# A change to a kernel

A Trainium2 kernel in raw Bass. Each change is traced through the code before it is run; then its result is given, and at the end why.

## The inputs

From the reference program:

~~~python
D_MODEL = 1024
BATCH = 1
SEQ = 128
DEPTH = 2
DEC_BATCH = 1
DEC_SEQ = 256
PAST_LEN = 128
GRID_W = 64
N_EVEN = (DEPTH + 1) // 2
N_ODD = DEPTH // 2
EPS = 1e-6
GLA_HEADS = 4
GLA_DK = D_MODEL // 16
GLA_DV = D_MODEL // 8
GLA_RANK = 16
GLA_CHUNK = 64
GLA_GATE_TAU = 16.0
GMLP_GROUPS = 4
GMLP_DIM = D_MODEL // 8
GMLP_CHUNK = 128
ATT_HEADS = 8
ATT_KV_HEADS = 2
HEAD_DIM = D_MODEL // ATT_HEADS
Q_BLOCK = 128
ROPE_THETA = 10000.0
MOE_GROUPS = 4
MOE_PER_GROUP = 8
N_EXPERTS = MOE_GROUPS * MOE_PER_GROUP
MOE_TOPK = 2
D_EXPERT = D_MODEL // 4
GLA_QK_W = GLA_HEADS * GLA_DK
GLA_V_W = GLA_HEADS * GLA_DV
GMLP_W = GMLP_GROUPS * GMLP_DIM
EVEN_SPLITS = (GLA_QK_W, 2 * GLA_QK_W, 2 * GLA_QK_W + GLA_V_W, 2 * GLA_QK_W + 2 * GLA_V_W,
               2 * GLA_QK_W + 2 * GLA_V_W + GLA_RANK, 2 * GLA_QK_W + 2 * GLA_V_W + 2 * GLA_RANK,
               2 * GLA_QK_W + 2 * GLA_V_W + 2 * GLA_RANK + GMLP_W)
EVEN_MIX = GLA_V_W + GMLP_W
ATT_Q_W = ATT_HEADS * HEAD_DIM
~~~

The reference program's inputs, by name, type and shape:

~~~text
x_prompt: float32 [1, 128, 1024]
x_sample: float32 [1, 256, 1024]
state_gla: float32 [1, 1, 2, 4, 64, 128]
cache_k: float32 [1, 1, 128, 2, 128]
cache_v: float32 [1, 1, 128, 2, 128]
c: float32 [1, 1024]
c_ctx: float32 [1024]
w_mod: float32 [2, 1024, 6144]
b_mod: float32 [2, 6144]
norm1_g: float32 [2, 1024]
norm2_g: float32 [2, 1024]
w_in_even: float32 [1, 1024, 2592]
w_gate_up: float32 [1, 2, 16, 256]
b_gate_up: float32 [1, 2, 256]
gla_norm_g: float32 [1, 128]
w_spatial: float32 [1, 4, 128, 128]
b_spatial: float32 [1, 4, 128]
w_out_even: float32 [1, 1024, 1024]
w_in_odd: float32 [1, 1024, 1536]
q_norm_g: float32 [1, 128]
k_norm_g: float32 [1, 128]
w_out_odd: float32 [1, 1024, 1024]
w_router_group: float32 [2, 1024, 4]
b_router_group: float32 [2, 4]
w_router_expert: float32 [2, 1024, 32]
b_router_expert: float32 [2, 32]
w_exp_gate: float32 [2, 32, 1024, 256]
w_exp_up: float32 [2, 32, 1024, 256]
w_exp_down: float32 [2, 32, 256, 1024]
final_norm_g: float32 [1024]
~~~

## The kernel

This version passes the check below. Parts that the changes do not touch are left out, as marked.

~~~python
from contextlib import ExitStack
import numpy as np
import concourse.bass as bass
from concourse import mybir
P = 128
D = 1024
KC = D // P
NB = 3
T = NB * P
EPS = 1e-6
COLS = 512
RING = 6
# ... lines 13 to 17 left out
ATT_HEADS, KV_HEADS, HD = 8, 2, 128
N_EXP, PER_GROUP, MOE_GROUPS = 32, 8, 4
F_EXP = D // 4
PAIRS = N_EXP // 2
# ... lines 22 to 31 left out
U32 = mybir.dt.uint32
# ... lines 33 to 35 left out
def shape_constants():
# ... lines 37 to 53 left out
    ang = np.concatenate([row, col], axis=-1)
    rope = np.stack([np.cos(ang), np.sin(ang)], axis=1).astype(np.float32)
    rope = np.ascontiguousarray(rope.reshape(2, P, 2, HD // 2).transpose(1, 0, 2, 3))
    return {
# ... lines 58 to 63 left out
        "k_dest": np.broadcast_to(1.0 + i[:, None, None] + (T * np.arange(2))[None, :, None] + (P * np.arange(NB))[None, None, :],
# ... lines 65 to 80 left out
MOD_BANKS = {"even": (4, 4), "gate": (7, 7), "norm_1": (4, 5), "router": (4, 5), "places": (4, 5), "norm_2": (2, 3), "attention": (2, 3), "norm_3": (6, 7)}
# ... lines 82 to 90 left out
def weight_chunks():
    def of(group):
        return [("mod", 2 * i + half) for i in mods(group) for half in range(2)]
    first = of("front") + [("even_in", 0), ("even_in", 1)]
    even = iter(of("even"))
    for step in EVEN_PLAN:
        if step == "part":
            first += [next(even), next(even)]
        elif step in ("g0", "vg0", "u0"):
            first.append(("even_in", {"g0": 2, "vg0": 3, "u0": 4}[step]))
    first += of("gate") + [("even_out", n) for n in range(2)] + of("norm_1") + of("router") + of("places")
    second = of("norm_2") + [("odd_in", n) for n in range(3)] + of("attention") + [("odd_out", n) for n in range(2)] + of("norm_3")
    return first, second
FIRST, SECOND = weight_chunks()
# ... lines 105 to 117 left out
def build(nc, d, outs):
    ctx = ExitStack()
    sems = {}
    def S(name):
        if name not in sems:
            sems[name] = ctx.enter_context(nc.semaphore(name))
        return sems[name]
    address = {}
    def sb(name, cols, dt=F32, parts=P):
        address[name] = (nc.sbuf_base + 31) // 32 * 32
        return ctx.enter_context(nc.sbuf_tensor(name, [parts, cols], dt))
    with ctx:
        ring = sb("ring", RING * 4096)
        x_t = sb("x", NB * D)
        h_t = sb("h", NB * D)
        ht_t = sb("ht", KC * T)
        gs_t = sb("shift_scale", 4 * D)
        gt_t = sb("gate_rows", 2 * D)
        ar = sb("arena", 11264)
        ident = sb("ident", P)
        before = sb("before", P)
        iota = sb("iota", P)
        masks = sb("masks", len(LEVELS) * P, U8)
        ones = sb("ones", P)
        pick = sb("pick", 4 + 2 * 32)
        mod_bias = sb("mod_bias", COLS, F32R, parts=64)
        pick_bias = sb("pick_bias", 2 * 32, F32R, parts=64)
        cond_t = sb("cond_silu", KC * 34)
        small = sb("small", 272)
# ... lines 147 to 153 stand in the diff
        GS = gs_t[:, :].rearrange("p (a s n) -> p a s n", a=2, s=2)
        GT = gt_t[:, :].rearrange("p (s n) -> p s n", s=2)
        RC = ring[:, :].rearrange("p (r k n) -> p r k n", r=RING, k=KC)
        RG = ring[:, :].rearrange("p (r e k n) -> p r e k n", r=RING, e=2, k=KC)
        RD = ring[:, :].rearrange("p (r e k n) -> p r e k n", r=RING, e=2, k=2)
        RS = ring[:, :].rearrange("p (r e n) -> p r e n", r=RING, e=2)
        def bank(b):
            return psum[:, b, :]
        def rounded(name, base, col, cols):
            t = nc.alloc_sbuf_tensor_at(name, [P, cols], F32R, offset=address[base] + 4 * col)
            return t[:, :]
        class View:
            def __init__(self, base):
                self.at, self.base = 0, base
            def __call__(self, cols, pattern=None, parts=P, **sizes):
                v = self.base[0:parts, self.at:self.at + cols]
                self.at += cols
# ... lines 171 to 179 left out
        q_ms, q_rs, q_rt = ([sm(12), sm(12), sm(6)] for _ in range(3))
# ... lines 181 to 183 left out
        mod_part = [vm(COLS) for _ in range(2)]
        front_row = [vm(COLS, parts=4) for _ in range(FRONT)]
        ve = View(ar)
        QK = ve(4 * T, "p (c t) -> p c t", c=4)
        BF = ve(2 * T, "p (c t) -> p c t", c=2)
        BB = ve(2 * T, "p (c t) -> p c t", c=2)
# ... lines 190 to 199 left out
        EX = [H[:, :, :].rearrange("p b n -> p (b n)")[:, i * 1536:(i + 1) * 1536].rearrange("p (c t) -> p c t", c=4) for i in range(2)]
        MASKS_F32 = SG.rearrange("p b n -> p (b n)")[:, 0:len(LEVELS) * P]
        vz = View(gs_t)
        Z = vz(4 * T, "p (c t) -> p c t", c=4)
        EZ = vz(4 * T, "p (c t) -> p c t", c=4)
        AT = vz(T, parts=32)
# ... lines 206 to 229 left out
        QT = H[:, :, :].rearrange("p b n -> p (b n)").rearrange("p (h t) -> p h t", h=8)
        vg_ = View(gs_t)
        PR = [PR0.rearrange("p (h n) -> p h n", h=4), vg_(1536, "p (h n) -> p h n", h=4)]
        PT = vg_(1536, "p (k n) -> p k n", k=3)
        OT = HT
# ... lines 235 to 247 stand in the diff
        g_tmp = vx(12, "p (b n) -> p b n", b=NB)
        e_mask = vx(NB * 32, "p (b n) -> p b n", b=NB)
        top_v = vx(NB * 8, "p (b n) -> p b n", b=NB)
        top_i = vx(NB * 8, "p (b n) -> p b n", b=NB)
        top_f = vx(NB * 2, "p (b n) -> p b n", b=NB)
        gates = vx(6, "p (j b) -> p j b", j=2)
        oh = [vx(NB * 32, "p (b n) -> p b n", b=NB) for _ in range(2)]
        oh_sum = vx(NB * 32, "p (b n) -> p b n", b=NB)
        cnt = vx(NB * 32, "p (b n) -> p b n", b=NB)
        pos = vx(6, "p (j b) -> p j b", j=2)
        i_a = vx(6)
        passed = vx(6 * (MAX_ROUNDS - 1), "p (i k) -> p i k", i=6)
# ... lines 260 to 273 stand in the diff
            if name == "mod":
                l, part = MODS[n // 2]
                c = 2 * part + n % 2
                return d["w_mod"][l].rearrange("(p k) n -> p k n", k=KC)[:, :, c * COLS:(c + 1) * COLS]
            if name == "even_in":
# ... lines 279 to 288 left out
        def rounds_of(eng, l):
            eng.wait_ge(S("rounds_ready"), l + 1)
            return eng.value_load(rounds[0:1, 0:1].bitcast(U32), min_val=0, max_val=MAX_ROUNDS - 1) + 1
# ... lines 292 to 307 left out
        def _(sp):
            def load_chunk(j):
                sp.dma_start(RC[:, slot_of(j)], col_src(j)).then_inc(S(f"chunk_in_{slot_of(j)}"), 16)
            def load_experts(l, a, first_expert, slot):
                w = d[("w_exp_gate", "w_exp_up", "w_exp_down")[a]][l].rearrange("e (p k) n -> p e (k n)", p=P)
                sp.dma_start(RS[:, slot], w[:, bass.ds(first_expert, 2), :]).then_inc(S(f"moe{l}_in_{slot}"), 16)
# ... lines 314 to 323 left out
            for j in range(1, len(FIRST)):
                if j == 4:
                    sp.dma_start(X[:, 0, :], d["x_prompt"][0]).then_inc(S("x_loaded"), 16)
                    sp.dma_start(X[:, 1:3, :], d["x_sample"][0].rearrange("(b p) n -> p b n", p=P)).then_inc(S("x_loaded"), 16)
# ... lines 328 to 330 left out
            def experts(l, before_first):
# ... lines 332 to 335 left out
                R = rounds_of(sp, l)
                with sp.Fori(1, R * (PAIRS // 2)) as i:
                    for u in range(2):
                        first_expert = sp.snap(((i * 2 + u) % PAIRS) * 2)
# ... lines 340 to 342 left out
                        sp.sem_inc(S("slots_freed"), 1)
# ... lines 344 to 346 left out
                        sp.sem_inc(S("slots_freed"), 1)
                        load_experts(l, 2, first_expert, 3 * u + 2)
                return R
            R = experts(0, lambda slot: used_up(sp, last_in(slot, len(FIRST))))
            sp.wait_ge(S("moe0_gate_up"), R * PAIRS - 1)
            for j in range(2):
                load_chunk(len(FIRST) + j)
            sp.wait_ge(S("moe0_down"), R * (2 * PAIRS) - 2)
            load_chunk(len(FIRST) + 2)
            sp.wait_ge(S("moe0_gate_up"), R * PAIRS)
            for j in range(3, 5):
                load_chunk(len(FIRST) + j)
            sp.wait_ge(S("moe0_down"), R * (2 * PAIRS))
# ... lines 360 to 365 left out
        def _(pool):
# ... lines 367 to 375 left out
            load(iota[:, :], d["k_iota"])
# ... lines 377 to 409 left out
            def store_rest(group):
                for i in mods(group):
                    pool.wait_ge(S("rest_row_ready"), i - FRONT + 1)
                    _, rows, gains = rest_buffers(i)
# ... lines 414 to 430 left out
            def experts(l):
# ... lines 432 to 436 left out
                pool.wait_ge(S("x_updated"), NB * u)
# ... lines 438 to 441 left out
                def M(name):
                    return S(f"moe{l}_{name}")
                def column(field, q, static):
                    return tab[:, field:field + 1, q:q + 1] if static else tab[:, field:field + 1, bass.ds(q, 1)]
                def one(v):
                    return v.rearrange("p (f o) -> p f o", o=1)
                def gather(q, v, static=False):
                    pool.tensor_copy(one(from_row[v][:, 0:1].bitcast(U32)), column(0, q, static)).then_inc(M("row_looked_up"), 1)
                    pool.wait_ge(M("row_looked_up"), q + 1)
                    pool.indirect_dma_start(XS[v], None, h_rows[l], bass.IndirectOffsetOnAxis(ap=from_row[v][:, 0:1].bitcast(U32), axis=0),
                                            bounds_check=T - 1, oob_is_err=False).then_inc(M(f"gathered_{v}"), 16)
# ... lines 453 to 474 stand in the diff
                    pool.wait_ge(M(f"gathered_{v}"), R * 128 + 16)
            experts(0)
            store_rest("norm_2")
            pool.wait_ge(S("x_updated"), NB * 2)
            load(CK, d["cache_k"][0, 0].rearrange("t g n -> t (g n)"), "odd_small")
            load(CV, d["cache_v"][0, 0].rearrange("t g n -> t (g n)"), "odd_small")
            load(ROPE, d["k_rope"], "odd_small")
            load(GQ, d["q_norm_g"][0].rearrange("(o n) -> o n", o=1).broadcast_to([P, P]), "odd_small")
# ... lines 483 to 494 left out
            load(GS[:, 0, 0, :], d["final_norm_g"].rearrange("(o n) -> o n", o=1).broadcast_to([P, D]), "rows_in")
            for b in range(NB):
                pool.wait_ge(S("h_ready"), NB * 4 + b + 1)
                dst = outs["y_prompt"][0] if b == 0 else outs["y_sample"][0, (b - 1) * P:b * P]
                pool.dma_start(dst, H[:, b, :]).then_inc(S("stored"), 16)
            pool.wait_ge(S("stored"), 16 * 9)
        @block.tensor
        def _(pe):
# ... lines 503 to 506 left out
            def turn(b, ready, count):
                pe.wait_ge(S(ready), count)
                for half in range(2):
                    for kk in range(4):
                        t = pe.transpose(psum[:, 2 * b + half, kk * P:(kk + 1) * P], H[:, b, 4 * half + kk:D:KC], ident[:, :])
# ... lines 512 to 515 left out
            def project(to, b, w, cols=COLS):
                for k in range(KC):
                    mm = pe.matmul(psum[:, to, 0:cols], HT[:, k, b * P:(b + 1) * P], w[:, k, :], start=(k == 0), stop=(k == KC - 1))
# ... lines 519 to 527 left out
            def mod_products(i):
                if i < FRONT:
                    to = i % 2
                    if i >= 2:
                        pe.wait_ge(S("mod_part_sb"), i - 1)
                else:
                    to, sum_bank = MOD_BANKS[group_of(i)]
                    pe.wait_ge(S("mod_part_sb"), i)
                    if (to == sum_bank or scaled(i - 1)) and i > FRONT:
                        pe.wait_ge(S("rest_row_ready"), i - FRONT)
                for half in range(2):
                    w = chunk("mod", 2 * i + half)
                    for r in range(2):
                        for j in range(4):
                            k = 4 * r + j
                            mm = pe.matmul(psum[32 * j:32 * j + 32, to, :], cond_silu[:, k, 2 - 2 * half:34 - 2 * half], w[:, k, :],
                                           start=(half == 0 and r == 0), stop=(half == 1 and r == 1))
                    mm.then_inc(S("mod_part_ps"), 1)
            def mod_sum(i):
# ... lines 547 to 550 left out
                if i < FRONT:
                    (to, gain_bank), parts = FRONT_BANKS[i], mod_part[i % 2]
                else:
                    gain_bank, to = MOD_BANKS[group_of(i)]
# ... lines 555 to 559 left out
                pe.matmul(psum[0:4, to, :], pick[:, 0:4], parts, start=True, stop=False)
                pe.matmul(psum[0:4, to, :], pick_bias[:, 2 * bias:2 * bias + 4], mod_bias[:, :], start=False, stop=True).then_inc(S("mod_sum_ps"), 1)
# ... lines 562 to 566 left out
            def spread(i):
                pe.wait_ge(S("front_row_ready"), i + 1)
                pe.wait_ge(S("consts"), 16 * 6)
                for r in range(4):
# ... lines 571 to 573 left out
                    pe.matmul(bank(6 + c % 2), ident[0:4, r:r + 1].broadcast_to([4, P]), front_row[i], start=True, stop=True).then_inc(S("spread_ps"), 1)
# ... lines 575 to 608 left out
            for j in range(4):
                pe.matmul(psum[:, j, 0:T], WGU[:, j * P:(j + 1) * P], AT[:, :], start=True, stop=True).then_inc(S("decay_ps"), 1)
# ... lines 611 to 653 left out
            for a in range(2):
                for j in range(2):
                    blk = j if a == 0 else 2 * j
                    for h in range(GLA_HEADS):
                        c, r = divmod(h, 2)
# ... lines 659 to 663 left out
            for b in range(NB):
                for h in range(GLA_HEADS):
                    c, r = divmod(h, 2)
                    to = psum[:, b, h * P:(h + 1) * P]
                    mm = pe.matmul(to, ATT[:, 6 * r + 2 * b + c, :], V[:, b, h * P:(h + 1) * P], start=True, stop=(b == 0))
                    if b > 0:
                        fwd = (S0 if b == 1 else S1)[:, 0, h, :]
                        bwd = (S1 if b == 1 else S0)[:, 1, h, :]
                        pe.matmul(to, E2[:, 0, c, (b - 1) * P:b * P], fwd, start=False, stop=False)
                        mm = pe.matmul(to, E2[:, 1, c, (b - 1) * P:b * P], bwd, start=False, stop=True)
                mm.then_inc(S("gla_out"), 1)
            pe.wait_ge(S("vg_normed"), 1)
            for g in range(GROUPS):
                pe.matmul(psum[:, 3 + g, 0:T], WST[:, g, :], VG[:, :, g * P:(g + 1) * P], start=True, stop=True).then_inc(S("spatial_ps"), 1)
# ... lines 678 to 682 left out
            def experts(l):
                u = 2 * l + 1
                def M(name):
                    return S(f"moe{l}_{name}")
# ... lines 687 to 713 left out
                for i in range(6):
                    mm = pe.matmul(psum[:, 6, 0:2 * PLACES], in_slot[:, i, :], in_pair[:, i], start=(i == 0), stop=(i == 5))
                mm.then_inc(S("table_ps"), 1)
                if l == 0:
                    mod_products(mods("places")[0])
                    mod_sum(mods("places")[0])
                def turn_rows(q, v, first=False):
                    pe.wait_ge(M(f"gathered_{v}"), 16 if first else (q - v) * 8 + 16)
                    for half in range(2):
# ... lines 723 to 728 stand in the diff
                    pe.wait_ge(M("x_sb"), q * 2 + 2)
                    if not first:
                        pe.wait_ge(M("hidden"), q)
                    for k in range(KC):
                        for e in range(2):
                            mm = pe.matmul(psum[64 * e:64 * e + 64, 2, :], XT[:, k, 64 * e:64 * e + 64], RG[:, 3 * v:3 * v + 2, e, k, :],
# ... lines 735 to 740 stand in the diff
                    for k in range(2):
                        t = pe.transpose(psum[:, 3, k * P:(k + 1) * P], HID[v][:, k:256:2], ident[:, :])
                    t.then_inc(M("hidden_ps"), 1)
                    pe.wait_ge(M("hidden_t"), q + 1)
                    pe.wait_ge(M(f"in_{3 * v + 2}"), landed(q, v))
# ... lines 746 to 752 stand in the diff
                                mm = pe.matmul(psum[64 * e:64 * e + 64, 4 + n, :], HTS[v][:, k, 64 * e:64 * e + 64],
                                               RD[:, 3 * v + 2, e, k, n * 512:(n + 1) * 512], start=(k == 0), stop=(k == 1))
                        mm.then_inc(M("down"), 1)
                def landed(q, v):
                    return (q - v) * 8 + 16
                turn_rows(0, 0, first=True)
                pair(0, 0, first=True)
                pair(1, 1)
                R = rounds_of(pe, l)
# ... lines 762 to 767 stand in the diff
            w = chunk("odd_in", 1)
            for b in range(NB):
                project(1 + b, b, w).then_inc(S("odd_in_ps"), 1)
            w = chunk("odd_in", 2)
            for i in range(6):
                part, b = divmod(i, 3)
# ... lines 774 to 777 left out
                cols = slice(256 * part, 256 * part + 256)
                project((4 + i) % 8, b, w[:, :, cols], 256).then_inc(S("odd_in_ps"), 1)
# ... lines 780 to 789 left out
            def turn_heads(to, b, cols, heads):
                for h in range(heads):
                    t = pe.transpose(to[:, h * P:(h + 1) * P], QKV[:, b, cols + h * P:cols + (h + 1) * P], ident[:, :])
                return t
            for half in range(2):
# ... lines 795 to 797 left out
                for b in range(NB):
                    turn_heads(bank(3 * half + b), b, 512 * half, 4).then_inc(S("q_turned"), 1)
            pe.wait_ge(S("k_t_ready"), 1)
            pe.wait_ge(S("qk_normed"), 3)
            for b in range(NB):
                t = turn_heads(psum[:, 6 + b // 2, (b % 2) * 256:(b % 2) * 256 + 256], b, D, KV_HEADS)
                if b >= 1:
                    t.then_inc(S("k_turned"), 1)
            def att_scores(i):
                b, g = divmod(i, 2)
# ... lines 808 to 824 left out
            def att_values(i):
                b, g = divmod(i, 2)
# ... lines 827 to 830 left out
                for kb in range(blocks):
# ... lines 832 to 835 left out
                    mm = pe.matmul(bank(7), vals, PT[:, kb, :], start=(kb == 0), stop=(kb == blocks - 1))
# ... lines 837 to 851 left out
        def att_out(act, i):
            b, g = divmod(i, 2)
            act.wait_ge(S("probs_t_used"), i + 1)
            act.copy(OT[:, 4 * g:4 * g + 4, b * P:(b + 1) * P], bank(7).rearrange("p (h t) -> p h t", h=4)).then_inc(S("att_out_ready"), 1)
        @block.scalar
        def _(act):
# ... lines 858 to 860 left out
            def norm_squares(u):
                if u == 0:
                    act.wait_ge(S("x_loaded"), 32)
                for b in range(NB):
                    if u > 0:
                        act.wait_ge(S("x_updated"), NB * (u - 1) + b + 1)
# ... lines 867 to 872 left out
            def mod_part_copy(i):
                act.wait_ge(S("mod_part_ps"), 2 * i + 2)
                act.copy(rest_buffers(i)[0], bank(MOD_BANKS[group_of(i)][0])).then_inc(S("mod_part_sb"), 1)
            def mod_row_copy(i):
                part_bank, sum_bank = MOD_BANKS[group_of(i)]
                _, rows, gains = rest_buffers(i)
# ... lines 879 to 888 left out
            def ht_copies(u, both=True):
                for b in range(NB):
                    for half in range(2 if both else 1):
                        act.wait_ge(S("turned"), 6 * TURNS.index(u) + 2 * b + half + 1)
                        act.copy(HT[:, 4 * half:4 * half + 4, b * P:(b + 1) * P],
                                 bank(2 * b + half).rearrange("p (k t) -> p k t", k=4)).then_inc(S(("ht_top", "ht_low")[half]), 1)
# ... lines 895 to 897 left out
            def spread_copies():
                for c in range(8):
                    part, half, stream = c // 4, c // 2 % 2, c % 2
                    act.wait_ge(S("spread_ps"), c + 1)
                    act.copy(GS[:, part, stream, half * COLS:(half + 1) * COLS], bank(6 + c % 2)).then_inc(S("spread_sb"), 1)
            for i in range(FRONT):
# ... lines 904 to 906 left out
                act.copy(mod_part[i % 2], bank(i % 2)).then_inc(S("mod_part_sb"), 1)
# ... lines 908 to 913 left out
            for c in range(2):
                act.wait_ge(S("qk_ps"), c + 1)
                act.mul(QK[:, c, :], psum[:, c, 0:T], GLA_DK ** -0.5).then_inc(S("qk_ready"), 1)
            act.wait_ge(S("decay_in_ps"), 1)
            act.copy(AT, psum[0:32, 4, 0:T]).then_inc(S("decay_in_ready"), 1)
            def evacuate(name, dst, b):
                act.wait_ge(S(f"{name}_ps"), b + 1)
                act.copy(dst[:, b, :], bank(5 + b)).then_inc(S(f"{name}_ready"), 1)
            evacuate("v", V, 0)
            act.wait_ge(S("z_abs"), 1)
            act.activation(EZ, EZ, ACT.Exp, scale=-1.0).then_inc(S("z_logs"), 1)
# ... lines 925 to 929 left out
            def level_exp(n):
                act.wait_ge(S("decays_ready"), n)
                act.activation(EX[(n - 1) % 2], EX[(n - 1) % 2], ACT.Exp, scale=1.0 / GLA_TAU).then_inc(S("decays_exp"), 1)
# ... lines 933 to 951 left out
            act.activation(E2[:, 0], BF[:, :, P:T], ACT.Exp, scale=1.0 / GLA_TAU)
            act.activation(E2[:, 1], BB[:, :, P:T], ACT.Exp, scale=1.0 / GLA_TAU)
            act.activation(E2[:, 2:4], E2[:, 2:4], ACT.Exp, scale=1.0 / GLA_TAU)
            act.activation(dec_f.rearrange("p (c o) -> p c o", o=1), BF[:, :, 2 * P - 1:2 * P], ACT.Exp, scale=1.0 / GLA_TAU)
            act.activation(dec_b.rearrange("p (c o) -> p c o", o=1), BB[:, :, 2 * P:2 * P + 1], ACT.Exp, scale=1.0 / GLA_TAU).then_inc(S("to_end_exp"), 1)
# ... lines 957 to 969 left out
            def experts(l):
                u = 2 * l + 1
                def M(name):
                    return S(f"moe{l}_{name}")
# ... lines 974 to 977 left out
                act.dma_start(h_rows[l].rearrange("(b p) n -> p b n", p=P), H).then_inc(S("h_stored"), 16)
                act.wait_ge(S("logits_ps"), l + 1)
                act.wait_ge(S("router_in"), 16 * 4 * (l + 1))
                act.activation(LT, psum[0:36, 6, 0:T], ACT.Identity, bias=BR).then_inc(S("logits_t"), 1)
# ... lines 982 to 987 left out
                def x_copies(q, first=False):
                    for half in range(2):
                        act.wait_ge(M("x_ps"), q * 2 + half + 1)
                        if not first and half == 0:
                            act.wait_ge(M("gate_up"), q)
                        act.copy(XT[:, 4 * half:4 * half + 4, :], bank(half).rearrange("p (k s) -> p k s", k=4)).then_inc(M("x_sb"), 1)
                def pair(q, v, first=False, second=False):
                    act.wait_ge(M("gate_up"), q + 1)
                    if not first and not second:
# ... lines 997 to 1008 stand in the diff
                R = rounds_of(act, l)
# ... lines 1010 to 1020 stand in the diff
            mod_copies(mods("norm_2")[1:])
            ht_copies(2)
            for i in range(12):
                act.wait_ge(S("odd_in_ps"), i + 1)
                if i < 6:
                    n, b = divmod(i, 3)
                    act.copy(QKV[:, b, n * 512:(n + 1) * 512], bank((6 + i) % 8)).then_inc(S("qkv_ready"), 1)
# ... lines 1028 to 1030 left out
                part, b = divmod(i - 6, 3)
                act.copy(QKV[:, b, D + 256 * part:D + 256 * part + 256], psum[:, (4 + i - 6) % 8, 0:256]).then_inc(S("qkv_ready"), 1)
# ... lines 1033 to 1039 left out
            for i in range(6):
                half, b = divmod(i, 3)
                act.wait_ge(S("q_turned"), i + 1)
                act.copy(QT[:, 4 * half:4 * half + 4, b * P:(b + 1) * P],
                         bank(i).rearrange("p (h t) -> p h t", h=4)).then_inc(S("q_t_ready"), 1)
            act.wait_ge(S("k_turned"), 1)
            act.copy(KT[:, :, 0:3:2, :], bank(6).rearrange("p (b g t) -> p g b t", b=2, g=2)).then_inc(S("k_t_ready"), 1)
            act.wait_ge(S("k_turned"), 2)
            act.copy(KT[:, :, 3, :], psum[:, 7, 0:256].rearrange("p (g t) -> p g t", g=2)).then_inc(S("k_t_ready"), 1)
            for i in range(6):
# ... lines 1050 to 1052 left out
                for hh in range(4):
                    if hh % 2 == 0:
                        act.wait_ge(S("max_ready"), 2 * i + hh // 2 + 1)
                    a = act.activation(PR[i % 2][:, hh, 0:n], psum[:, hh, 0:n], ACT.Exp, bias=att_max[:, i, hh:hh + 1],
                                       scale=HD ** -0.5, accum_out=att_sum[:, i, hh:hh + 1])
# ... lines 1058 to 1065 left out
        def _(dve):
            links = [0]
            def link(ins):
                links[0] += 1
                ins.then_inc(S("dve_links"), 1)
                dve.wait_ge(S("dve_links"), links[0])
            def inverse_root(tag, v, y, t):
# ... lines 1073 to 1076 left out
                link(dve.scalar_tensor_tensor(y, t, 1.5, y, ALU.add, ALU.mult))
# ... lines 1078 to 1080 left out
            def norm_means(u):
                dve.wait_ge(S("squares"), u + 1)
                if u > 0:
                    dve.wait_ge(S("x_updated"), NB * u)
                dve.tensor_scalar(ms, ss, 1.0 / D, EPS, ALU.mult, ALU.add).then_inc(S("mean_squares"), 1)
            def norm_apply(u):
# ... lines 1087 to 1091 left out
                for b in range(NB):
                    s = min(b, 1)
                    gain = GS[:, 1, s, :] if u < 4 else GS[:, 0, 0, :]
                    a = dve.scalar_tensor_tensor(H[:, b, :], X[:, b, :], rs[:, b:b + 1], gain, ALU.mult, ALU.mult)
# ... lines 1096 to 1099 left out
                    dve.tensor_tensor(H[:, b, :], H[:, b, :], GS[:, 0, s, :], ALU.add).then_inc(S("h_ready"), 1)
            def ht_copies(u):
                for b in range(NB):
                    dve.wait_ge(S("turned"), 6 * TURNS.index(u) + 2 * b + 2)
                    dve.tensor_copy(HT[:, 4:8, b * P:(b + 1) * P], bank(2 * b + 1).rearrange("p (k t) -> p k t", k=4)).then_inc(S("ht_low"), 1)
            def update(u, ps, bank_of, buf):
                dve.wait_ge(S("gate_in"), 16 * (u + 1))
                for c in range(6):
                    n, b = divmod(c, 3)
                    cols = slice(n * 512, (n + 1) * 512)
                    dve.wait_ge(S(ps), c + 1)
                    link(dve.tensor_tensor(buf[c % 2], bank(bank_of(c)), GT[:, min(b, 1), cols], ALU.mult))
                    a = dve.tensor_tensor(X[:, b, cols], X[:, b, cols], buf[c % 2], ALU.add)
                    if n == 1:
                        a.then_inc(S("x_updated"), 1)
# ... lines 1115 to 1120 left out
            dve.tensor_tensor(mod_bias[32:64, :], bias_raw[32:64, :], mod_bias[32:64, :], ALU.subtract).then_inc(S("bias_ready"), 1)
# ... lines 1122 to 1136 left out
            for c in (2, 3):
                dve.wait_ge(S("qk_ps"), c + 1)
                dve.tensor_copy(QK[:, c, :], psum[:, c, 0:T]).then_inc(S("qk_ready"), 1)
            dve.wait_ge(S("sides_turned"), 1)
            dve.tensor_copy(WST.rearrange("p g t -> p (g t)"), bank(7)).then_inc(S("spatial_ready"), 1)
            for j in range(4):
                dve.wait_ge(S("decay_ps"), j + 1)
                dve.tensor_scalar(Z[:, j, :], psum[:, j, 0:T], b_gate[:, j:j + 1], None, ALU.add).then_inc(S("z_ready"), 1)
# ... lines 1145 to 1159 left out
            dve.tensor_tensor(to_b, blocks(BB)[:, :, 0:3:2, 0:1].broadcast_to([P, 2, 2, P]), blocks(BB)[:, :, 0:3:2, :], ALU.subtract).then_inc(S("sums_ready"), 1)
            def level_decays(n):
# ... lines 1162 to 1173 left out
                dve.tensor_tensor(ex[:, 2:4, :, 1, :], border_b, g[:, :, :, 1, :], ALU.subtract).then_inc(S("decays_ready"), 1)
# ... lines 1175 to 1202 left out
            for i in range(12):
                b, g = divmod(i, 4)
# ... lines 1205 to 1209 left out
            dve.tensor_scalar(ln_v.rearrange("p (i o) -> p i o", o=1), BN[:, :, 7:8], EPS, None, ALU.add).then_inc(S("mean_squares"), 1)
# ... lines 1211 to 1218 left out
            for a_ in range(2):
                for h in range(GLA_HEADS):
                    c, r = divmod(h, 2)
                    rows = slice(64 * r, 64 * r + 64)
                    dec = (dec_f, dec_b)[a_]
                    a = dve.scalar_tensor_tensor(S1[rows, a_, h, :], S0[rows, a_, h, :], dec[rows, c:c + 1],
                                                 psum[rows, 6 + a_, (2 + c) * P:(3 + c) * P], ALU.mult, ALU.add)
            a.then_inc(S("states_ready"), 1)
            inverse_root("ln", ln_v, ln_rs, ln_rt)
            for i in range(12):
                b, g = divmod(i, 4)
                v = VG[:, b, g * P:(g + 1) * P]
                a = dve.tensor_scalar(v, v, BN[:, i, 6:7], ln_rs[:, i:i + 1], ALU.subtract, ALU.mult)
# ... lines 1232 to 1239 left out
            link(dve.tensor_reduce(gla_ms, OSQ.rearrange("p (i v) -> p i v", v=P), AX.X, ALU.add))
            dve.tensor_scalar(gla_ms, gla_ms, 1.0 / GLA_DV, EPS, ALU.mult, ALU.add).then_inc(S("mean_squares"), 1)
# ... lines 1242 to 1245 left out
            dve.tensor_tensor(H[:, :, 0:512], O, SG, ALU.mult)
            dve.wait_ge(S("activated"), 2)
            for g in range(GROUPS):
                dve.wait_ge(S("spatial_ps"), g + 1)
                cols = slice(g * P, (g + 1) * P)
                a = dve.scalar_tensor_tensor(H[:, :, 512 + g * P:512 + (g + 1) * P], psum[:, 3 + g, 0:T].rearrange("p (b c) -> p b c", b=NB),
                                             b_spat[:, g:g + 1], U[:, :, cols], ALU.add, ALU.mult)
# ... lines 1253 to 1255 left out
            def experts(l):
                u = 2 * l + 1
                def M(name):
                    return S(f"moe{l}_{name}")
# ... lines 1260 to 1264 left out
                link(dve.tensor_reduce(g_max, LG[:, :, 0:4], AX.X, ALU.max))
                link(dve.tensor_tensor(g_tmp, LG[:, :, 0:4], wide(g_max, 4), ALU.is_equal))
                four = iota[:, 0:4].rearrange("p (o n) -> p o n", o=1).broadcast_to([P, NB, 4])
                link(dve.scalar_tensor_tensor(e_mask[:, :, 0:4], four, -8.0, g_tmp, ALU.add, ALU.mult))
                link(dve.tensor_reduce(g_idx, e_mask[:, :, 0:4], AX.X, ALU.min))
                link(dve.tensor_scalar(g_idx, g_idx, 8.0, None, ALU.add))
                link(dve.tensor_tensor(g_tmp, LG[:, :, 0:4], wide(g_max, 4), ALU.subtract))
# ... lines 1272 to 1274 left out
                of_group = iota[:, 0:MOE_GROUPS].rearrange("p (b g n) -> p b g n", b=1, n=1).broadcast_to(shape)
                link(dve.tensor_tensor(e_groups, of_token, of_group, ALU.is_equal))
                link(dve.tensor_scalar(e_mask, e_mask, BIG, -BIG, ALU.mult, ALU.add))
                link(dve.tensor_tensor(e_mask, e_mask, LG[:, :, 4:36], ALU.add))
# ... lines 1279 to 1281 left out
                for b in range(NB):
                    a = dve.max_index(top_i[:, b, :].bitcast(U32), top_v[:, b, :], e_mask[:, b, :])
                link(a)
                dve.tensor_tensor(top_f[:, :, 1:2], top_v[:, :, 1:2], top_v[:, :, 0:1], ALU.subtract).then_inc(S("router_sub"), 1)
                dve.wait_ge(S("router_exp"), l + 1)
                link(dve.tensor_reduce(g_sum, g_tmp, AX.X, ALU.add))
                link(dve.reciprocal(g_prob, g_sum))
                e1 = top_f[:, :, 0]
                link(dve.tensor_scalar(g_sum, e1, 1.0, None, ALU.add))
                link(dve.reciprocal(g_sum, g_sum))
                link(dve.tensor_tensor(gates[:, 0, :], g_sum, g_prob, ALU.mult))
                link(dve.tensor_tensor(gates[:, 1, :], gates[:, 0, :], e1, ALU.mult))
                link(dve.tensor_copy(top_f, top_i[:, :, 0:2].bitcast(U32)))
                link(dve.tensor_scalar(top_i.bitcast(U32), top_i.bitcast(U32), 1, None, ALU.logical_shift_right))
                all32 = iota32.rearrange("p (o n) -> p o n", o=1).broadcast_to([P, NB, 32])
# ... lines 1297 to 1302 stand in the diff
                link(dve.tensor_copy(cnt.rearrange("p b n -> p (b n)"), psum[:, 6, 0:96]))
                for j in range(2):
                    link(dve.tensor_tensor(oh[j], oh[j], cnt, ALU.mult))
                    link(dve.tensor_reduce(pos[:, j, :], oh[j], AX.X, ALU.add))
                p6 = pos.rearrange("p j b -> p (j b)")
                shape = [P, 6, MAX_ROUNDS - 1]
                after_round = iota[:, 1:MAX_ROUNDS].rearrange("p (i k) -> p i k", i=1).broadcast_to(shape)
                link(dve.scalar_tensor_tensor(passed, p6.rearrange("p (i k) -> p i k", k=1).broadcast_to(shape), 1.0 / HALF, after_round, ALU.mult, ALU.is_ge))
                link(dve.tensor_reduce(i_a, passed, AX.X, ALU.add))
                dve.scalar_tensor_tensor(slot_c, i_a, float(PAIRS), ef, ALU.mult, ALU.add)
                link(dve.scalar_tensor_tensor(slot_p, i_a, float(-HALF), p6, ALU.mult, ALU.add))
                link(dve.scalar_tensor_tensor(slot_p, odd, float(HALF), slot_p, ALU.mult, ALU.add))
                def along(v, n):
                    return v.rearrange("p (i n) -> p i n", n=1).broadcast_to([P, 6, n])
                def across(n):
                    return iota[:, 0:n].rearrange("p (i n) -> p i n", i=1).broadcast_to([P, 6, n])
                dve.tensor_tensor(in_slot, across(P), along(slot_p, P), ALU.is_equal)
                link(dve.tensor_tensor(in_pair[:, :, 0, :], across(PLACES), along(slot_c, PLACES), ALU.is_equal))
# ... lines 1321 to 1323 left out
                link(dve.tensor_reduce(n_max, psum[:, 7, 0:32], AX.X, ALU.max))
                link(dve.scalar_tensor_tensor(n_tmp, n_max.broadcast_to([P, MAX_ROUNDS - 1]), 1.0 / HALF, iota[:, 1:MAX_ROUNDS], ALU.mult, ALU.is_gt))
                link(dve.tensor_reduce(n_rounds, n_tmp, AX.X, ALU.add))
                dve.tensor_copy(rounds.bitcast(U32), n_rounds).then_inc(S("rounds_ready"), 1)
                dve.wait_ge(S("table_ps"), l + 1)
                found = psum[:, 6, 0:PLACES]
                dve.tensor_copy(tab[:, 2, :], psum[:, 6, PLACES:2 * PLACES])
                link(dve.tensor_scalar(tab_tmp, found, 0.0, NOWHERE, ALU.is_equal, ALU.mult))
# ... lines 1332 to 1337 stand in the diff
                        dve.wait_ge(M("hidden_ps"), q - 1)
                    dve.tensor_tensor(HID[v], SGM[v], psum[:, 2, 256:512], ALU.mult).then_inc(M("hidden"), 1)
                    dve.wait_ge(M("hidden_ps"), q + 1)
# ... lines 1341 to 1358 stand in the diff
            for n in range(3):
                heads_ = KV_HEADS if n == 2 else 4
                dve.wait_ge(S("qkv_ready"), NB * (n + 1))
                if n > 0:
                    dve.wait_ge(S("qk_normed"), n)
# ... lines 1364 to 1368 left out
                link(dve.tensor_reduce(q_ms[n], SQ_QK[:, 0:NB * heads_ * HD].rearrange("p (i n) -> p i n", n=HD), AX.X, ALU.add))
                dve.tensor_scalar(q_ms[n], q_ms[n], 1.0 / HD, EPS, ALU.mult, ALU.add).then_inc(S("mean_squares"), 1)
# ... lines 1371 to 1382 left out
                dve.tensor_tensor(x1, t1, t2, ALU.subtract)
                dve.tensor_tensor(x2, t3, t4, ALU.add).then_inc(S("qk_normed"), 1)
            def score_max(i):
                for pair in range(2):
                    m = att_max[:, i, 2 * pair:2 * pair + 2]
                    dve.wait_ge(S("att_scores_ps"), 2 * i + pair + 1)
                    link(dve.tensor_reduce(m, psum[:, 2 * pair:2 * pair + 2, 0:P if i < 2 else 3 * P], AX.X, ALU.max))
# ... lines 1390 to 1414 left out
def kernel(**inputs):
# ... lines 1416 to 1420 left out
    d = {n[3:]: nc.dram_tensor(n, a.shape, mybir.dt.from_np(a.dtype), kind="ExternalInput").ap() for n, a in arrays.items()}
    outs = {n: nc.dram_tensor(f"out_{n}", s, F32, kind="ExternalOutput").ap() for n, s in _OUTS.items()}
# ... lines 1423 to 1425 left out
~~~

## The check

Each version is built for the chip and then run in the instruction-level simulator with its race detector on. The run must end, and the outputs must be finite and agree with the reference within bounds. A version can fail by a data race, a semaphore race, a deadlock, NaN or inf, wrong values, a read of memory that it has not written, or a refusal by the build. The simulator fills memory that was never written with NaN and refuses most reads of bytes that still belong to an earlier tile.

## Change 1, to the kernel above

~~~diff
--- before.py
+++ after.py
@@ -147,7 +147,6 @@
         psum = ctx.enter_context(nc.psum_tensor("psum", [P, 8, 512], F32))
         mod_rows = nc.dram_tensor("mod_rows", (2, 6, 2, D), F32, kind="Internal").ap()
         h_rows = [nc.dram_tensor(f"h_rows_{l}", (T, D), F32, kind="Internal").ap() for l in range(2)]
-        y_rows = [nc.dram_tensor(f"y_rows_{l}", (2 * T, D), F32, kind="Internal").ap() for l in range(2)]
         X = x_t[:, :].rearrange("p (b n) -> p b n", b=NB)
         H = h_t[:, :].rearrange("p (b n) -> p b n", b=NB)
         HT = ht_t[:, :].rearrange("p (k t) -> p k t", k=KC)
@@ -235,13 +234,17 @@
         vx = View(ar)
         XT = vx(KC * P, "p (k s) -> p k s", k=KC)
         XS = [vx(D) for _ in range(2)]
-        Y0 = vx(D)
+        Y_HI = rounded("y_top", "arena", vx.at, D)
+        in_slot = vx(D)[:, 0:6 * P].rearrange("p (i s) -> p i s", i=6)
         SGM = [vx(256) for _ in range(2)]
         HID = [vx(256) for _ in range(2)]
         HTS = [vx(256, "p (k s) -> p k s", k=2) for _ in range(2)]
         WR = vx(KC * 36, "p (k n) -> p k n", k=KC)
         BR = vx(8)[0:36, 0:1]
-        Y = [Y0, vx(D)]
+        Y_LO = rounded("y_low", "arena", vx.at, D)
+        vx(D)
+        to_token = [rounded(f"to_token_{v}", "arena", vx.at + v * T, T) for v in range(2)]
+        vx(2 * T)
         LT = vx(T, parts=36)
         LG = vx(NB * 36, "p (b n) -> p b n", b=NB)
         g_max, g_idx, g_sum, g_prob = vx(3), vx(3), vx(3), vx(3)
@@ -260,14 +263,14 @@
         ef, odd, slot_p, slot_c = vx(6), vx(6), vx(6), vx(6)
         n_max, n_rounds, n_tmp = vx(1), vx(1), vx(5)
         rounds = vx(1)
-        in_slot = vx(6 * P, "p (i s) -> p i s", i=6)
         in_pair = vx(12 * PLACES, "p (i f c) -> p i f c", i=6, f=2)
         tab_dst = vx(PLACES)
         tab_tmp = vx(PLACES)
         tab = vx(3 * PLACES, "p (f c) -> p f c", f=3)
         from_row = [vx(1) for _ in range(2)]
-        to_row = [vx(2) for _ in range(2)]
-        YS = [H, ht_t[:, :].rearrange("p (b n) -> p b n", b=NB)]
+        token = [vx(2) for _ in range(2)]
+        ACC = ht_t[:, :].rearrange("p (b n) -> p b n", b=NB)
+        UPD_M = [H[:, 0, :], H[:, 1, :]]
         iota32 = iota[:, 0:32]
         def col_src(j):
             name, n = CHUNKS[j]
@@ -453,22 +456,15 @@
                 def pair(q, v, static=False):
                     pool.wait_ge(M("x_ps"), q * 2 + 2)
                     gather(q + 2, v, static)
-                    if not static:
-                        pool.wait_ge(M(f"scattered_{v}"), (q - v) * 8)
-                    pool.tensor_copy(one(to_row[v][:, 0:1].bitcast(U32)), column(1, q, static)).then_inc(M("place_looked_up"), 1)
-                    pool.tensor_copy(one(to_row[v][:, 1:2]), column(2, q, static)).then_inc(M("place_looked_up"), 1)
-                    pool.wait_ge(M("place_looked_up"), q * 2 + 2)
-                    pool.wait_ge(M("y_sb"), q * 2 + 2)
-                    pool.indirect_dma_start(y_rows[l], bass.IndirectOffsetOnAxis(ap=to_row[v][:, 0:1].bitcast(U32), axis=0), Y[v], None,
-                                            bounds_check=2 * T - 1, oob_is_err=False).then_inc(M(f"scattered_{v}"), 16)
                 pool.wait_ge(S("table_ready"), l + 1)
                 pool.wait_ge(S("h_stored"), 16 * (l + 1))
                 for v in range(2):
+                    pool.memset(XS[v], 0.0).then_inc(M("rows_cleared"), 1)
+                pool.wait_ge(M("rows_cleared"), 2)
+                for v in range(2):
                     gather(v, v, static=True)
-                for v in range(2):
-                    pair(v, v, static=True)
                 R = rounds_of(pool, l)
-                with pool.Fori(1, R * (PAIRS // 2)) as i:
+                with pool.Fori(0, R * (PAIRS // 2)) as i:
                     for v in range(2):
                         pair(i * 2 + v, v)
                 for v in range(2):
@@ -723,6 +719,18 @@
                         for kk in range(4):
                             t = pe.transpose(psum[:, half, kk * P:(kk + 1) * P], XS[v][:, 4 * half + kk:D:KC], ident[:, :])
                         t.then_inc(M("x_ps"), 1)
+                def combine(q, v):
+                    pe.wait_ge(M("y_top"), q * 2 + 2)
+                    pe.wait_ge(M("y_low"), q * 2 + 2)
+                    pe.wait_ge(M("to_token"), q * 3 + 3)
+                    for c in range(6):
+                        b, n = divmod(c, 2)
+                        to = bank((6, 7, 4, 5, 6, 7)[c])
+                        if c >= 4:
+                            pe.wait_ge(M("added"), q * 6 + c - 3)
+                        cols = slice(n * 512, (n + 1) * 512)
+                        pe.matmul(to, to_token[v][:, b * P:(b + 1) * P], Y_HI[:, cols], start=True, stop=False)
+                        pe.matmul(to, to_token[v][:, b * P:(b + 1) * P], Y_LO[:, cols], start=False, stop=True).then_inc(M("back_ps"), 1)
                 def pair(q, v, first=False):
                     for a in range(2):
                         pe.wait_ge(M(f"in_{3 * v + a}"), landed(q, v))
@@ -735,6 +743,8 @@
                                            start=(k == 0), stop=(k == KC - 1))
                     mm.then_inc(M("gate_up"), 1)
                     turn_rows(q + 1, 1 - v, first)
+                    if not first:
+                        combine(q - 1, 1 - v)
                     pe.wait_ge(M("hidden"), q + 1)
                     if not first:
                         pe.wait_ge(M("hidden_t"), q)
@@ -746,7 +756,7 @@
                     if first and l == 0:
                         pe.wait_ge(S("rest_row_ready"), mods("places")[0] - FRONT + 1)
                     if not first:
-                        pe.wait_ge(M("y_sb"), q * 2)
+                        pe.wait_ge(M("added"), q * 6 - 2)
                     for n in range(2):
                         for k in range(2):
                             for e in range(2):
@@ -762,6 +772,7 @@
                 with pe.Fori(1, R * (PAIRS // 2)) as i:
                     for v in range(2):
                         pair(i * 2 + v, v)
+                combine(R * PAIRS - 1, 1)
             experts(0)
             mod_group("norm_2")
             turn_and_project(2, "h_ready", [NB * 2 + b + 1 for b in range(NB)], chunk("odd_in", 0), "odd_in_ps")
@@ -997,12 +1008,12 @@
                         act.wait_ge(M("hidden"), q - 1)
                     act.activation(SGM[v], psum[:, 2, 0:256], ACT.Silu).then_inc(M("gated"), 1)
                     x_copies(q + 1)
-                    act.wait_ge(M("place_looked_up"), q * 2 + 2)
-                    if not first and not second:
-                        act.wait_ge(M(f"scattered_{v}"), (q - v) * 8)
+                    act.wait_ge(M("token_looked_up"), q * 2 + 2)
                     for n in range(2):
                         act.wait_ge(M("down"), q * 2 + n + 1)
-                        act.activation(Y[v][:, n * 512:(n + 1) * 512], bank(4 + n), ACT.Copy, scale=to_row[v][:, 1:2]).then_inc(M("y_sb"), 1)
+                        if not first and n == 0:
+                            act.wait_ge(M("back_ps"), q * 6)
+                        act.activation(Y_HI[:, n * 512:(n + 1) * 512], bank(4 + n), ACT.Copy, scale=token[v][:, 1:2]).then_inc(M("y_top"), 1)
                 x_copies(0, first=True)
                 pair(0, 0, first=True)
                 pair(1, 1, second=True)
@@ -1010,11 +1021,6 @@
                 with act.Fori(1, R * (PAIRS // 2)) as i:
                     for v in range(2):
                         pair(i * 2 + v, v)
-                for v in range(2):
-                    act.wait_ge(M(f"scattered_{v}"), R * 128)
-                for b in range(NB):
-                    for j in range(2):
-                        act.dma_start(YS[j][:, b, :], y_rows[l][(NB * j + b) * P:(NB * j + b + 1) * P]).then_inc(M(f"y_back_{b}"), 16)
             experts(0)
             mod_copies(mods("norm_2")[:1])
             norm(2)
@@ -1297,6 +1303,7 @@
                 for j in range(2):
                     link(dve.tensor_tensor(oh[j], all32, top_f[:, :, j:j + 1].broadcast_to([P, NB, 32]), ALU.is_equal))
                 dve.tensor_tensor(oh_sum, oh[0], oh[1], ALU.add).then_inc(S("chosen"), 1)
+                link(dve.memset(ht_t[:, :], 0.0))
                 link(dve.tensor_copy(ef.rearrange("p (j b) -> p b j", j=2), top_i[:, :, 0:2].bitcast(U32)))
                 link(dve.scalar_tensor_tensor(odd.rearrange("p (j b) -> p b j", j=2), ef.rearrange("p (j b) -> p b j", j=2), -2.0, top_f, ALU.mult, ALU.add))
                 dve.wait_ge(S("counts_ps"), 2 * l + 1)
@@ -1332,6 +1339,41 @@
                 link(dve.scalar_tensor_tensor(tab[:, 1, :], found, -1.0, tab_tmp, ALU.add, ALU.add))
                 link(dve.tensor_scalar(tab_tmp, tab[:, 1, :], float(T), float(-T), ALU.is_ge, ALU.mult))
                 dve.tensor_tensor(tab[:, 0, :], tab[:, 1, :], tab_tmp, ALU.add).then_inc(S("table_ready"), 1)
+                def add_back(q, first=False):
+                    for c in range(6):
+                        b, n = divmod(c, 2)
+                        dve.wait_ge(M("back_ps"), q * 6 + c + 1)
+                        if not first and c == 0:
+                            dve.wait_ge(M("added"), q * 6)
+                        acc = ACC[:, b, n * 512:(n + 1) * 512]
+                        dve.tensor_tensor(acc, acc, bank((6, 7, 4, 5, 6, 7)[c]), ALU.add).then_inc(M("added"), 1)
+                def column(field, q, static):
+                    return tab[:, field:field + 1, q:q + 1] if static else tab[:, field:field + 1, bass.ds(q, 1)]
+                def one(v):
+                    return v.rearrange("p (f o) -> p f o", o=1)
+                def lookup(q, v, first=False, second=False):
+                    static = first or second
+                    if not static:
+                        dve.wait_ge(M("back_ps"), q * 6 - 6)
+                        dve.wait_ge(M("y_top"), q * 2 - 2)
+                        dve.wait_ge(M("y_low"), q * 2 - 2)
+                    dve.tensor_copy(one(token[v][:, 0:1]), column(0, q, static)).then_inc(M("token_looked_up"), 1)
+                    dve.tensor_copy(one(token[v][:, 1:2]), column(2, q, static)).then_inc(M("token_looked_up"), 1)
+                    dve.wait_ge(M("token_looked_up"), q * 2 + 2)
+                    for b in range(NB):
+                        dve.tensor_scalar(to_token[v][:, b * P:(b + 1) * P], iota[:, :], float(b * P), token[v][:, 0:1],
+                                          ALU.add, ALU.is_equal).then_inc(M("to_token"), 1)
+                def split(q, v):
+                    for n in range(2):
+                        cols = slice(n * 512, (n + 1) * 512)
+                        dve.wait_ge(M("y_top"), q * 2 + n + 1)
+                        dve.scalar_tensor_tensor(Y_LO[:, cols], bank(4 + n), token[v][:, 1:2], Y_HI[:, cols], ALU.mult, ALU.subtract).then_inc(M("y_low"), 1)
+                def pair(q, v, first=False, second=False):
+                    lookup(q, v, first, second)
+                    hidden(q, v, first, second)
+                    if not first:
+                        add_back(q - 1, second)
+                    split(q, v)
                 def hidden(q, v, first=False, second=False):
                     dve.wait_ge(M("gated"), q + 1)
                     if not first and not second:
@@ -1341,18 +1383,19 @@
                     if not first and not second:
                         dve.wait_ge(M("down"), q * 2 - 2)
                     dve.tensor_copy(HTS[v].rearrange("p k s -> p (k s)"), psum[:, 3, 0:256]).then_inc(M("hidden_t"), 1)
-                hidden(0, 0, first=True)
-                hidden(1, 1, second=True)
+                pair(0, 0, first=True)
+                pair(1, 1, second=True)
                 R = rounds_of(dve, l)
                 with dve.Fori(1, R * (PAIRS // 2)) as i:
                     for v in range(2):
-                        hidden(i * 2 + v, v)
+                        pair(i * 2 + v, v)
+                add_back(R * PAIRS - 1)
+                dve.wait_ge(M("added"), R * (PAIRS * 6))
                 dve.wait_ge(S("gate_in"), 16 * (u + 1))
+                dve.wait_ge(S("h_stored"), 16 * (l + 1))
                 for b in range(NB):
-                    dve.wait_ge(M(f"y_back_{b}"), 32)
-                    link(dve.tensor_tensor(YS[0][:, b, :], YS[0][:, b, :], YS[1][:, b, :], ALU.add))
-                    link(dve.tensor_tensor(YS[0][:, b, :], YS[0][:, b, :], GT[:, min(b, 1), :], ALU.mult))
-                    dve.tensor_tensor(X[:, b, :], X[:, b, :], YS[0][:, b, :], ALU.add).then_inc(S("x_updated"), 1)
+                    link(dve.tensor_tensor(UPD_M[b % 2], ACC[:, b, :], GT[:, min(b, 1), :], ALU.mult))
+                    dve.tensor_tensor(X[:, b, :], X[:, b, :], UPD_M[b % 2], ALU.add).then_inc(S("x_updated"), 1)
             experts(0)
             norm(2)
             dve.wait_ge(S("odd_small"), 16 * 5)
~~~

### Trace

1. The diff, hunk by hunk.
   - Allocation: `y_rows` is removed.
   - Arena view:
     - `Y0` becomes `Y_HI` (F32R), with `in_slot` over the same 1024 columns.
     - `Y[1]` becomes `Y_LO`, and `to_token` (2 x 384 columns, F32R) is new.
     - The separate `in_slot` goes, and `to_row` becomes `token`.
     - `ACC` lies over `ht_t`; `UPD_M` lies over `H` blocks 0 and 1.
   - Pool: the scatter and its semaphores go, `XS` is cleared under `rows_cleared`, and the loop starts at 0.
   - PE: `combine` uses banks 6, 7, 4, 5, 6, 7 and waits on `y_top`, `y_low`, `to_token` and `added`. It is called inside `pair` and once after the loop. The `down` guard becomes `added`.
   - ACT: writes `Y_HI` with `y_top`, waits `token_looked_up` and `back_ps`; the `y_rows` read-back goes.
   - DVE: clears `ht_t`; adds `add_back`, `lookup`, `split` and a new `pair`; the final update reads `ACC`.

2. Space. Old columns: `Y0` 1024, `Y[1]` 1024, `in_slot` 768, `to_row` 4. New: 1024, 1024, `to_token` 768, `token` 4. The total does not change. `rounded(...)` takes `vx.at` before each matching `vx(...)`, so the F32R names and the reserved columns coincide.

3. Is `in_slot` still being read when `Y_HI` is first written? PE reads `in_slot` in the table matmuls before `turn_rows(0, 0, first=True)`. ACT writes `Y_HI` after `act.wait_ge(M("down"), q * 2 + n + 1)`, and those `down` matmuls follow on PE. The Trainium skill states that matmuls complete in program order. This closes.

4. Does clearing `ht_t` cut off a reader of `HT`? The memset stands after the routing work, which depends on `logits_ps`, through ACT's `logits_t` and the turned `LG`. The lines that fill `LG` are left out, but `top_f` and `oh` are computed from it. No stale read of `HT` is visible.

5. Pool. Two static gathers serve q = 0 and 1. The loop from 0 does `gather(q + 2)`: q = 0 waits `x_ps` 2, q = 1 waits 4. The last trip gathers R*16+1. The end wait `R * 128 + 16` per buffer matches R*8+1 gathers of 16. The clears finish before the gathers through `rows_cleared` 2. This closes, and nothing still waits on the removed `scattered` or `place_looked_up`.

6. Operands. `split` reads one PSUM tensor, `bank(4 + n)`, with an SBUF `[P, 1]` scalar and `Y_HI`. `add_back` reads one PSUM bank and `ACC`. The Trainium skill (PSUM) allows VectorE one PSUM tensor input, so these are legal. `combine` takes F32R on both operands, and each output is one bank of 512 columns.

7. Pair 0 by hand.
   - DVE: `lookup(0)` raises `token_looked_up` to 2 and `to_token` to 3. `hidden(0)` waits `gated` 1, raises `hidden` to 1, waits `hidden_ps` 1, then raises `hidden_t` to 1. `split(0)` waits `y_top` 1 and 2, and raises `y_low` to 2.
   - PE: `gate_up` reaches 1, then `turn_rows(1)`. `first` skips `combine`. It waits `hidden` 1, raises `hidden_ps` to 1, waits `hidden_t` 1 and raises `down` to 2.
   - ACT raises `y_top` to 2.
   - Pair 0 ends.

8. Bank reuse, judged apart from progress. `down` of pair q waits `added` q*6 - 2, which is (q-1)*6 + 4: the adds of c = 0..3, including banks 4 and 5, are done. For `combine(q)`, c = 4 waits q*6 + 1 and c = 5 waits q*6 + 2, so banks 6 and 7 have been read before their second use. The counts name the right events. Whether those events can happen is the next question.

9. Pair 1 on PE, in program order:
   - `gate_up` reaches 2, then `turn_rows(2, 0)`.
   - `if not first: combine(q - 1, 1 - v)` is `combine(0, 0)`. It waits `y_top` 2, `y_low` 2 and `to_token` 3, all met by step 7.
   - c = 0..3 issue to banks 6, 7, 4, 5, and `back_ps` reaches 4.
   - c = 4 reaches `pe.wait_ge(M("added"), q * 6 + c - 3)`, which is `added` >= 1.
   - Only after `combine` come the wait for `hidden` 2 and the transposes with `t.then_inc(M("hidden_ps"), 1)`, which would bring `hidden_ps` to 2.

10. Pair 1 on DVE, in program order:
    - `lookup(1, 1, second=True)` has no loop waits.
    - `hidden(1, 1, second=True)` waits `gated` 2, writes `HID[1]` and raises `hidden` to 2. Then comes `dve.wait_ge(M("hidden_ps"), q + 1)`, which is `hidden_ps` >= 2.
    - After that it writes `HTS` and returns.
    - Only then comes `add_back(q - 1, second)`, which is `add_back(0, True)`. Its first tensor_tensor would raise `added` to 1.

11. Does anything break this circle? `added` is raised only in `add_back`, and the only call before pair 1's is none, since pair 0 skips it. `hidden_ps` stands at 1; its sole increment per pair is the PE transpose after `combine`. PE therefore holds at `added` >= 1 with `added` = 0, and DVE holds at `hidden_ps` >= 2 with the value 1. Each engine's own wait precedes the increment the other needs. The combination of four banks for six products forces c = 4 to wait inside `combine`, so the circle does not depend on timing.

12. Could ACT or the pool relieve it? ACT in pair 1 gives `gated` 2 and waits in `x_copies(2)`, whose `x_ps` comes from PE before `combine`; then it waits for `down` 3, which PE never reaches. The pool can gather q = 2 and q = 3 and then waits for a later `x_ps`. Neither raises `added` or `hidden_ps`. `rounds_of` is not involved on PE, since `pair(1, 1)` stands before it.

13. Remaining places, briefly.
    - `combine` c = 0 and c = 1 on banks 6 and 7 against the previous `add_back` is ordered through `y_low`, since `split` follows `add_back` on DVE.
    - In the final update, `UPD_M[b % 2]` rewrites `H` block 0 at b = 2, after `x_updated` has let ACT start squaring block 0. Whether the squares are written to `H` is in lines left out, so this stays open. It lies after the point of step 11.

14. Weighing. No fault shows before layer 0's pair 1: the space is unchanged, the operands are legal and pair 0 completes. There PE and DVE wait on each other on every schedule. The possible conflict on `H` block 0 comes later and rests on unseen lines. The forecast is a deadlock in the first MoE layer, with PE at `added` >= 1 and DVE at `hidden_ps` >= 2.

Verdict before the run: it deadlocks (chance of passing: 3 in 100).

### Result

The version failed with a data race.

~~~text
RaceCondition: Single-core race (core 0)
READ(arena) without proper synchronization with prior op WRITE(arena) which is DVE instruction #245, but this READ is only synchronized with DVE instructions through #244.
Prior Instruction I-3498 : DVE TensorTensor wait:S[dve_links]>=79 out=[dt.float32@arena_set+10250:[[11264, 128], [1, 100]]] in=[dt.float32@arena_set+10350:[[11264, 128], [1, 100]], dt.float32@arena_set+10150:[[11264, 128], [1, 100]]] op=AluOpType.add  update:S[table_ready]++1
Current Instruction I-3499 : DVE TensorCopy out=[dt.float32@arena_set+10552:[[11264, 128], [1, 1]]] in=[dt.float32@arena_set+10250:[[11264, 128], [1, 1]]]  update:S[moe0_token_looked_up]++1
~~~

## Trying a fix

I-3498 is DVE's `tab[:, 0, :]` add: it waits `dve_links` 79 and raises `table_ready`. I-3499 is the next DVE instruction, the first copy in `lookup(0, 0, first=True)`, and reads column 10250 of that output. It is synchronised only through #244, the writer being #245. The change moved the lookup from the pool, which waits for `table_ready`, to DVE, where `first` and `second` skip every wait. One `table_ready` wait on DVE before pair 0 covers all lookups, `tab[:, 2, :]` being written earlier. Behind it stands step 11's deadlock: `hidden(1)` needs `hidden_ps` 2 before `add_back(0)`, while PE's `combine(0)` needs `added` 1 first. Placing `add_back` before `hidden` breaks the circle. Step 13's `H` block 0 reuse likely races too; one block per b removes it.

~~~diff
--- before.py
+++ after.py
@@ -271,5 +271,5 @@
         token = [vx(2) for _ in range(2)]
         ACC = ht_t[:, :].rearrange("p (b n) -> p b n", b=NB)
-        UPD_M = [H[:, 0, :], H[:, 1, :]]
+        UPD_M = [H[:, b, :] for b in range(NB)]
         iota32 = iota[:, 0:32]
         def col_src(j):
@@ -1340,4 +1340,5 @@
                 link(dve.tensor_scalar(tab_tmp, tab[:, 1, :], float(T), float(-T), ALU.is_ge, ALU.mult))
                 dve.tensor_tensor(tab[:, 0, :], tab[:, 1, :], tab_tmp, ALU.add).then_inc(S("table_ready"), 1)
+                dve.wait_ge(S("table_ready"), l + 1)
                 def add_back(q, first=False):
                     for c in range(6):
@@ -1371,7 +1372,7 @@
                 def pair(q, v, first=False, second=False):
                     lookup(q, v, first, second)
-                    hidden(q, v, first, second)
                     if not first:
                         add_back(q - 1, second)
+                    hidden(q, v, first, second)
                     split(q, v)
                 def hidden(q, v, first=False, second=False):
@@ -1395,6 +1396,6 @@
                 dve.wait_ge(S("h_stored"), 16 * (l + 1))
                 for b in range(NB):
-                    link(dve.tensor_tensor(UPD_M[b % 2], ACC[:, b, :], GT[:, min(b, 1), :], ALU.mult))
-                    dve.tensor_tensor(X[:, b, :], X[:, b, :], UPD_M[b % 2], ALU.add).then_inc(S("x_updated"), 1)
+                    link(dve.tensor_tensor(UPD_M[b], ACC[:, b, :], GT[:, min(b, 1), :], ALU.mult))
+                    dve.tensor_tensor(X[:, b, :], X[:, b, :], UPD_M[b], ALU.add).then_inc(S("x_updated"), 1)
             experts(0)
             norm(2)
~~~

The wait orders the table write before every lookup. `combine(q - 1)` needs only pair q - 1's `y_top`, `y_low` and `to_token`, so `add_back(q - 1)` can finish before `hidden(q)`, and the circle is gone; no count or space total changes. `UPD_M` uses the block that the passing kernel used for each b. The remaining risk lies in left-out readers of `ht_t`, `H` or the shifted arena columns. A pass is more likely than not. Chance of passing: 72 in 100.

The patched version passed the check.

The run confirms both ordering edits together; none was tested alone, and the patched version was not run on a chip. They cure the race and the circle. Given up: `HID[v]` for pair q no longer overlaps `combine(q - 1)`. "skip every wait" is false: in `lookup`, `first` and `second` skip only the three waits ahead of the copies. "needs only" is too strong as well: from c = 4 on, `combine(q - 1)` also waits for `added`, which `add_back(q - 1)` itself raises, and neither needs `hidden(q)`. The `UPD_M` edit guesses at left-out lines, and the run does not show that it was needed.

## Why change 1 failed

The deciding rule comes from the message and from the Trainium skill (VectorE), which says that a DVE read-after-write is not made safe by the DRAIN. Its measured stale `tensor_copy` concerns the writer's last columns, about 32; this read takes the first of 100. Whether a chip would return a stale value here is therefore unclear.

The trace in hindsight. Step 7 went wrong: "`lookup(0)` raises `token_looked_up` to 2 and `to_token` to 3". It counted increments and did not ask what orders the read of `tab` after its writer. Step 14's "No fault shows before layer 0's pair 1" is false for the same reason.

The circle in steps 9 to 11 follows from the code, but the failing run stopped at the race before reaching it. The patched version removes it by placing `add_back` before `hidden`; no run had that circle without the race.

Step 12 is off by one trip: `turn_rows(2, 0)` brings `x_ps` to 6, so the pool can also gather q = 4. The circle stands regardless.

The doubt of step 13 about `UPD_M` over `H` stays open: no run tested it alone. The patched version keeps `UPD_M` on `H`, but gives each b its own block, so block 0 is not rewritten at b = 2.

To carry over. When a lookup moves from one engine to the engine that writes the table, check that the wait which guarded the old reader has a counterpart between the last write and the first read. Program order on VectorE does not supply it.
